# A change to a kernel

A Trainium2 kernel in raw Bass. Each change is traced through the code before it is run; then its result is given, and at the end why.

## The inputs

From the reference program:

~~~python
D_MODEL = 1024
BATCH = 1
SEQ = 512
DEPTH = 2
HEAD_DIM = 64
N_MEM = 256
MEM_HEADS = 4
CROSS_WIDTH = MEM_HEADS * HEAD_DIM
MIX_WIDTH = 12 * HEAD_DIM
ATTN_WIDTH = MIX_WIDTH + CROSS_WIDTH
EPS = 1e-6
NEG = -1e30
MLA_HEADS = 12
MLA_Q_RANK = 384
MLA_KV_RANK = 256
MLA_NOPE = 64
MLA_ROPE = 32
MLA_V = 64
MLA_QK = MLA_NOPE + MLA_ROPE
ROPE_THETA = 10000.0
Q_BLOCK = 128
MLA_IN = MLA_Q_RANK + MLA_KV_RANK + MLA_ROPE + CROSS_WIDTH
SWA_Q_HEADS = 12
SWA_KV_HEADS = 4
SWA_GROUP = SWA_Q_HEADS // SWA_KV_HEADS
WINDOW = 128
SWA_IN = (SWA_Q_HEADS + 2 * SWA_KV_HEADS) * HEAD_DIM + CROSS_WIDTH
D_FF = 4 * D_MODEL
N_MLA_LAYERS = (DEPTH + 1) // 2
N_SWA_LAYERS = DEPTH // 2
DEPTH_2 = 1
CONV_WIDTH_A = D_MODEL // 2
CONV_K = 3
N_HEADS = 8
N_KV_GROUPS = 2
HEADS_PER_GROUP = N_HEADS // N_KV_GROUPS
ATTN_WIDTH_2 = N_HEADS * HEAD_DIM
KV_WIDTH = N_KV_GROUPS * HEAD_DIM
CMP_BLOCK = 32
CMP_STRIDE = 16
SEL_BLOCK = 64
N_SEL = 16
WINDOW_2 = 512
N_NSA_BRANCH = 3
D_FF_2 = 2816
def setup_inputs(seed=0):
    out = dict(first_inputs(seed))
    for name, value in second_inputs(seed + 1).items():
        if name != "x":
            out[name + "_2"] = value
    return out
def setup_inputs(seed=0):
    import zlib
    import numpy as np
    out = dict(_drawn_inputs(seed))
    spreads = {}
    factors = {'attn_norm_g': 5.722,
     'mem_norm_g': 8.0,
     'mla_q_norm_g': 8.0,
     'mla_kv_norm_g': 8.0,
     'swa_sinks': 21.64,
     'norm1_g_2': 3.039,
     'q_norm_g_2': 31.841,
     'k_norm_g_2': 32.543,
     'cmp_k_pe_2': 23.021,
     'cmp_v_pe_2': 31.632,
     'norm2_g_2': 14.154,
     'ffn_conv_b_2': 20.921}
    for name, (base, spread) in spreads.items():
        noise = np.random.default_rng([zlib.crc32(name.encode()), seed]).standard_normal(out[name].shape)
        drawn = base * np.exp(spread * noise) if base else spread * noise
        out[name] = __import__('jax').numpy.asarray(drawn.astype(out[name].dtype))
    for name, factor in factors.items():
        out[name] = (out[name] * factor).astype(out[name].dtype)
    return out
~~~

## The kernel

This version passes the check below. Parts that the changes do not touch are left out, as marked.

~~~python
from contextlib import ExitStack
import numpy as np
import concourse.bass as bass
from concourse import mybir
F32 = mybir.dt.float32
F32R = mybir.dt.float32r
I32 = mybir.dt.int32
ALU = mybir.AluOpType
ACT = mybir.ActivationFunctionType
AXX = mybir.AxisListType.X
P = 128
S = 512
NT = S // P
D = 1024
# ... lines 15 to 21 stand in the diff
ROPE = 32
QK = HD + ROPE
KQ, KKV = 3, 2
NKV = 4
NH2 = 8
NG = 2
CMP = 32
NCMP = (S - CMP) // (CMP // 2) + 1
CH = 8
NCH = 4
FF2 = 22
# ... lines 33 to 39 stand in the diff
TWO_PI_1 = 6.28125
TWO_PI_2 = round((2 * np.pi - TWO_PI_1) * 2 ** 20) / 2 ** 20
TWO_PI_PARTS = [TWO_PI_1, TWO_PI_2, 2 * np.pi - TWO_PI_1 - TWO_PI_2]
PI_MAX = 3.1415925
SCALE = HD ** -0.5
MLA_SCALE = QK ** -0.5
# ... lines 46 to 54 left out
GAIN, NGAIN = columns([
# ... lines 56 to 58 left out
class Plan:
    def __init__(self):
        self.steps, self.tile0, self.out0 = {}, {}, {}
        self.tiles = self.outs = 0
# ... lines 63 to 128 left out
def over(fn, i, n=NCH):
    if isinstance(i, int):
        return fn(i)
    step = fn(1) - fn(0)
    assert all(fn(j) == fn(0) + j * step for j in range(n - 1))
    return i * step + fn(0) if step else fn(0)
class Order:
    def __init__(self, eng, sem):
        self.eng, self.sem, self.n, self.more = eng, sem, 0, 0
    def step(self, ins):
        ins.then_inc(self.sem, 1)
        self.n += 1
    def wait(self):
        self.eng.wait_ge(self.sem, self.more + self.n)
    def then(self, ins):
# ... lines 144 to 158 stand in the diff
    with ctx:
        def tensor(stack, name, shape, dt=F32):
            return stack.enter_context(nc.sbuf_tensor(name, shape, dt))
        X = tensor(ctx, "X", [P, KD, S])
        XH = tensor(ctx, "XH", [P, KD, S], F32R)
        XL = tensor(ctx, "XL", [P, KD, S], F32R)
        RAW = tensor(ctx, "RAW", [P, RING, TW])
        WH = tensor(ctx, "WH", [P, RING, TW], F32R)
        WL = tensor(ctx, "WL", [P, RING, TW], F32R)
        CT = tensor(ctx, "CT", [P, NCONST])
        GV = tensor(ctx, "GV", [P, NGAIN])
        ACC = tensor(ctx, "ACC", [P, S])
# ... lines 171 to 181 stand in the diff
            VM = tensor(block1, "VM", [P, 2, 2, MH * HD])
            PROB1 = tensor(block1, "PROB1", [P, 3, S])
            PT1 = tensor(block1, "PT1", [P, 2, S])
            QX = tensor(block1, "QX", [HD, MH, S])
            with ExitStack() as mla:
                V0 = tensor(mla, "V0", [P, NT, NH * HD])
                COS0 = tensor(mla, "COS0", [P, S])
                SIN0 = tensor(mla, "SIN0", [P, S])
# ... lines 190 to 206 left out
                DT = tensor(mlp, "DT", [P, 2, S])
            with ExitStack() as swa:
                Q1 = tensor(swa, "Q1", [HD, NH, S])
# ... lines 210 to 215 stand in the diff
            YAH = tensor(block2, "YAH", [P, 4, S], F32R)
            YAL = tensor(block2, "YAL", [P, 4, S], F32R)
            with ExitStack() as before:
# ... lines 219 to 228 left out
                with ExitStack() as q_k_v:
                    QN = tensor(q_k_v, "QN", [HD, NH2, S])
                    KN = tensor(q_k_v, "KN", [HD, 2, NG, S])
                    VN = tensor(q_k_v, "VN", [P, NT, 2 * P])
# ... lines 233 to 235 left out
                    GATE = tensor(q_k_v, "GATE", [P, NT, 24])
                    PROB2 = tensor(q_k_v, "PROB2", [P, 2, S])
                    PT2 = tensor(q_k_v, "PT2", [P, 2, S])
# ... lines 239 to 249 left out
        def signal(name):
            if name not in signals:
                signals[name] = ctx.enter_context(nc.semaphore(name))
            return signals[name]
# ... lines 254 to 256 left out
        drained = signal("drained")
# ... lines 258 to 262 left out
        def const(name, a=0, n=1):
            return CT[:, CONST[name] + a:CONST[name] + a + n]
        def gain(name, j=0):
            return GV[:, GAIN[name] + j:GAIN[name] + j + 1]
        IDENT, ONES, TRI = const("ident", 0, P), const("ones", 0, P), const("tri", 0, S)
# ... lines 268 to 274 stand in the diff
        def mix_tile(h, hi=None, lo=None):
            hi, lo = (XH, XL) if hi is None else (hi, lo)
            rows = slice(HD * (h % 2), HD * (h % 2) + HD)
# ... lines 278 to 284 stand in the diff
            units = []
            for h in range(NH):
                g = h // (NH // NKV)
# ... lines 288 to 298 stand in the diff
            for h in range(NH2):
                g = h // (NH2 // NG)
                for b in range(NT):
# ... lines 302 to 322 stand in the diff
            for u in units:
                u.head = h
                h += u.head_end is not None
        IN2 = []
        for o in [0, 1, 2, 3, 4, 5, 6, 7, 11, 15] + list(range(16, 28)):
            IN2.append(("out", o))
            after_out = {4: ("norm", 0), 5: ("rotate", 0), 6: ("norm", 1), 7: ("rotate", 1), 11: ("norm", 2),
                         15: ("rotate", 2), 16: ("norm", 3), 17: ("rotate", 3), 18: ("norm", 4),
# ... lines 331 to 336 left out
        def _(sp):
# ... lines 338 to 350 left out
            for m in range(KD):
                sp.wait_ge(drained, plan.out0["ffn_down"] + m + 1)
# ... lines 353 to 366 left out
        def _(pe):
# ... lines 368 to 371 left out
            def dense(steps_of, i, act, n_tok=S, token_major=(), ready=None, after=None, seen=None):
                seen = set() if seen is None else seen
                tiles_seen = set()
                first = steps_of(0 if not isinstance(i, int) else i)
                o0 = first[0][4]
                for j, (t, c, w, k, o, mark, start, stop) in enumerate(first):
# ... lines 378 to 386 left out
                    bank = BANK[o % RING]
# ... lines 388 to 400 left out
            def sums(norm, tokens=S):
                def step():
                    pe.wait_ge(added, SQUARES0[norm] + NORM_K[norm])
                    for t in range(tokens // P):
                        ins = pe.matmul(BANK[4][:, t:t + 1], ACC[:, blk(t)], ONES[:, 0:1], start=True, stop=True)
                    ins.then_inc(sums_done, 1)
                return step
            def scales(norm, tokens=S):
                def step():
                    n = NORM_NO[norm]
                    if n:
                        pe.wait_ge(scale_used, n)
                    pe.wait_ge(diag_done, n + 1)
                    pe.matmul(BANK[5][:, 0:tokens], ONES, ACC[:, 0:tokens], start=True, stop=True
                              ).then_inc(scale_done, 1)
                return step
            def attention(name, *ready):
                units, prob, pt = ATTENTION[name]
                for sem, value in ready:
                    pe.wait_ge(sem, value)
                n, ns, nt = len(units), len(SCORES), len(TURNED)
                for i in range(n + VALUE_LAG):
                    if i < n:
# ... lines 424 to 430 stand in the diff
                        u = units[j]
# ... lines 432 to 441 stand in the diff
                        u = units[j]
                        pe.wait_ge(signal(name + "_pt"), j + 1)
                        if u.head >= 2 and u.start and (j == 0 or units[j - 1].head != u.head):
                            pe.wait_ge(signal(name + "_lo"), u.head - 1)
                        for kb in range(u.nb):
                            w = min(P, u.nk - kb * P)
                            ins = pe.matmul(BANK[HEAD_OUT[u.head % 2]][0:HD, u.out_cols], u.values[kb],
                                            pt[j % len(pt)][0:w, blk(kb)],
                                            start=u.start and kb == 0, stop=u.stop and kb == u.nb - 1)
                        ins.then_inc(signal(name + "_values"), 1)
# ... lines 452 to 473 left out
            def rotate_key():
                pe.wait_ge(drained, plan.out0["in0"] + 6)
# ... lines 476 to 481 left out
            def rotate_query(h):
                def step():
                    pe.wait_ge(signal("q0_copied"), h + 1)
                    if h >= 2:
                        pe.wait_ge(signal("q0_rotated_read"), h - 1)
                    else:
                        pe.wait_ge(signal("key_placed"), 1)
                    pe.matmul(BANK[6 + h % 2][0:QK, :], const("rot96", 0, QK)[0:QK, :], TMP[0:QK, h % 2, :],
                              start=True, stop=True).then_inc(signal("q0_rotated"), 1)
                return step
            dense(lambda _: plan.steps["up0"], 0,
# ... lines 493 to 495 left out
                  after={14 + h + 1: [rotate_query(h)] for h in range(NH - 1)})
            rotate_query(NH - 1)()
            attention("mla", (drained, plan.out0["wo0"]), (signal("q0_done"), NH))
            dense(lambda _: plan.steps["wo0"], 0, operand(XH, XL), ready=heads_ready("mla"))
            mlp("mlp0")
            dense(lambda _: plan.steps["in1"], 0, operand(XH, XL), token_major={2 + b: b for b in range(NT)},
                  ready=lambda o, k, i: (signal("in1_x_lo"), k + 1, k),
                  after={0: [sums("in1")], 1: [scales("in1")]})
            attention("swa", (drained, plan.out0["wo1"]), (signal("dist_done"), 1))
            dense(lambda _: plan.steps["wo1"], 0, operand(XH, XL), ready=heads_ready("swa"))
            mlp("mlp1")
            sums("final")()
            scales("final")()
            def head_sums(j):
# ... lines 510 to 512 left out
                pe.matmul(BANK[6][:], const("head_ones", 0, P), ACC[:], start=True, stop=True
# ... lines 514 to 545 left out
            for what, j in IN2:
                if what == "out":
                    last = j
                else:
                    step = {"norm": head_sums, "rotate": head_rotate, "compress": compress}[what]
# ... lines 551 to 554 left out
            attention("nsa", (drained, plan.out0["merge"]), (signal("kc_done"), 1), (signal("gate_done"), NT),
# ... lines 556 to 575 left out
        def _(act):
            act.dma_start(CT[:], consts).then_inc(consts_in, 16)
            act.dma_start(GV[:], gains).then_inc(consts_in, 16)
# ... lines 579 to 582 left out
            def hi_part(tile_of, i, n_iter=NCH):
# ... lines 584 to 587 left out
                act.activation(WH[:, slot, :], RAW[:, slot, :], ACT.Copy).then_inc(hi_done, 1)
# ... lines 589 to 598 left out
            def square(norm, m, src, tokens=S):
                g = SQUARES0[norm] + m
                if g:
                    act.wait_ge(added, g)
                act.activation(SQ[:, 0:tokens], src, ACT.Square).then_inc(squared, 1)
            def std(norm, tokens=S):
                act.wait_ge(signal("var_done"), NORM_NO[norm] + 1)
                act.activation(STD[:, 0:tokens // P], VAR[:, 0:tokens // P], ACT.Sqrt).then_inc(std_done, 1)
# ... lines 607 to 623 stand in the diff
                        act.wait_ge(signal(name + "_turned"), j + 1)
                        if j >= len(pt):
                            act.wait_ge(signal(name + "_values"), j - len(pt) + 1)
                        w, cols = min(P, u.nk), u.nb * P
                        act.activation(pt[j % len(pt)][0:w, 0:cols], BANK[TURNED[j % len(TURNED)]][0:w, 0:cols],
                                       ACT.Copy).then_inc(signal(name + "_pt"), 1)
                    j = i - VALUE_LAG - 1
                    if j >= 0 and units[j].head_end:
                        u = units[j]
                        act.wait_ge(signal(name + "_values"), j + 1)
                        act.activation(u.head_end[0], BANK[HEAD_OUT[u.head % 2]][0:HD, :], ACT.Copy
                                       ).then_inc(signal(name + "_hi"), 1)
# ... lines 636 to 698 left out
            for m in range(KD):
                act.wait_ge(signal("mem_scaled"), m + 1)
                act.activation(MH_[:, m, :], TMP[:, m % 2, 0:NMEM], ACT.Copy).then_inc(signal("mem_hi"), 1)
# ... lines 702 to 706 left out
            def c_hi(first, n):
                for j in range(first, first + n):
                    act.wait_ge(signal("c_scaled"), j + 1)
                    act.activation(XH[:, j, :], TMP[:, j % 2, :], ACT.Copy).then_inc(signal("c_hi"), 1)
# ... lines 711 to 727 left out
            act.wait_ge(signal("c_lo"), KKV + KQ)
# ... lines 729 to 737 left out
            attention("mla")
            output_projection("wo0", "mlp0", "mlp0")
            mlp("mlp0", "in1", "attn1", "in1")
            act.dma_start(POSB1[:], pos_rows[0]).then_inc(signal("pos1_in"), 16)
            in1 = plan.out0["in1"]
            keep_ahead(in1)
# ... lines 744 to 749 stand in the diff
            act.dma_start(POSB2[:], pos_rows[1]).then_inc(signal("pos2_in"), 16)
            act.dma_start(W1[:], cmp_w1).then_inc(signal("w_cmp_in"), 16)
            act.dma_start(W2[:], cmp_w2).then_inc(signal("w_cmp_in"), 16)
# ... lines 753 to 764 left out
            def head_square(j):
# ... lines 766 to 770 left out
                act.activation(ACC[:], R32[:, j, :], ACT.Square).then_inc(signal("head_squares"), 1)
            last = 0
            for what, j in IN2:
                if what == "out":
# ... lines 775 to 782 left out
                    if j >= 18 and (j - 16) % 3 == 2:
                        m = (j - 16) // 3
                        act.wait_ge(signal("ya_done"), m + 1)
                        act.activation(YAH[:, m, :], PT2[:, m % 2, :], ACT.Copy).then_inc(signal("ya_hi"), 1)
                elif what == "norm":
                    act.wait_ge(signal("head_var"), j + 1)
                    act.activation(SQ[:], SQ[:], ACT.Sqrt).then_inc(signal("head_std"), 1)
                    if j < 5:
                        head_square(j + 1)
                elif what == "compress" and j == 1:
                    act.wait_ge(signal("cmp_bias"), 1)
                    for x_ in range(2):
                        act.activation(H1[:, x_, 0:2 * NCMP], BANK[4][0:HD, 64 * x_:64 * x_ + 2 * NCMP], ACT.Silu,
                                       bias=CB[0:HD, x_:x_ + 1]).then_inc(signal("cmp_silu"), 1)
                elif what == "compress" and j == 3:
                    act.wait_ge(signal("cmp_var"), 1)
                    act.activation(KC[:, 0:2 * NCMP], KC[:, 0:2 * NCMP], ACT.Sqrt).then_inc(signal("cmp_std"), 1)
            attention("nsa")
            mo = plan.out0["merge"]
            for m in range(KD):
                for g in range(2):
                    keep_ahead(mo + 4 * m + g)
                    act.wait_ge(drained, mo + 4 * m + g + 1)
                    act.activation(TMP[:, g, :], TMP[:, g, :], ACT.Sigmoid).then_inc(signal("merge_gate"), 1)
                keep_ahead(mo + 4 * m + 3)
                act.wait_ge(signal("mix_done"), m + 1)
                act.activation(MIXH[:, m, :], TMP[:, 0, :], ACT.Copy).then_inc(signal("mix_hi"), 1)
            output_projection("wo2", "norm2", "norm2")
            fo = plan.out0["ffn_up"]
            def ffn_body(i, keep, first=False):
                for j in range(2):
# ... lines 814 to 819 left out
                    act.activation(TMP[:, 1, :], TMP[:, 0, :], ACT.Silu, bias=b).then_inc(signal("silu_done"), 1)
                    keep(2 * j + 1)
                    act.wait_ge(signal("h2_done"), over(lambda c: 2 * c + j + 1, i, FF2 // 2 + 1))
                    dst = H2H[:, 2 * i + j, :] if isinstance(i, int) else \
                        H2H[:, bass.ds(i * 2 + j, 1), :].rearrange("p a n -> p (a n)")
                    act.activation(dst, SQ[:], ACT.Copy).then_inc(signal("h2_hi"), 1)
# ... lines 826 to 832 left out
        def _(dve):
            own = Order(dve, signal("dve_own"))
            def add_square(norm, m, tokens=S):
                g = SQUARES0[norm] + m
                dve.wait_ge(squared, g + 1)
                if m == 0:
                    ins = dve.tensor_copy(ACC[:, 0:tokens], SQ[:, 0:tokens])
                else:
# ... lines 841 to 847 stand in the diff
                                  ).then_inc(signal("var_done"), 1)
# ... lines 849 to 855 stand in the diff
            def scale_rows(norm, dst, tokens=S):
                n = NORM_NO[norm]
                dve.wait_ge(scale_done, n + 1)
                dve.tensor_copy(dst[:, 0:tokens], BANK[5][:, 0:tokens]).then_inc(scale_used, 1)
                dve.wait_ge(scale_used, n + 1)
            def x_lo(stage, norm_gain, m):
                dve.wait_ge(signal(stage + "_x_hi"), m + 1)
                dve.scalar_tensor_tensor(XL[:, m, :], X[:, m, :], gain(norm_gain, m), XH[:, m, :].bitcast(F32),
                                         ALU.mult, ALU.subtract).then_inc(signal(stage + "_x_lo"), 1)
# ... lines 865 to 878 stand in the diff
            def angles(pos, posf, inv, angle, turns, cos, sin, done):
                c1 = TWO_PI_PARTS
                own.then(dve.tensor_copy(posf, pos))
                own.then(dve.tensor_scalar(angle, posf, inv, None, ALU.mult))
                for dst, quarter in ((cos, 0.25), (sin, 0.0)):
                    own.then(dve.tensor_scalar(turns, angle, 1.0 / (2 * np.pi), quarter, ALU.mult, ALU.add))
                    own.then(dve.tensor_scalar(turns, turns, MAGIC, -MAGIC, ALU.add, ALU.add))
                    own.then(dve.scalar_tensor_tensor(dst, turns, -c1[0], angle, ALU.mult, ALU.add))
                    own.then(dve.scalar_tensor_tensor(dst, turns, -c1[1], dst, ALU.mult, ALU.add))
                    own.then(dve.scalar_tensor_tensor(dst, turns, -c1[2], dst, ALU.mult, ALU.add))
                    own.then(dve.tensor_scalar(dst, dst, 2 * np.pi * quarter, PI_MAX, ALU.add, ALU.min))
                    dve.tensor_scalar(dst, dst, -PI_MAX, None, ALU.max).then_inc(signal(done), 1)
            def attention(name):
                units, prob, pt = ATTENTION[name]
                n = len(units)
# ... lines 894 to 931 stand in the diff
                        hi, lo = u.head_end
                        dve.wait_ge(signal(name + "_hi"), u.head + 1)
                        dve.tensor_tensor(lo, BANK[HEAD_OUT[u.head % 2]][0:HD, :], hi.bitcast(F32), ALU.subtract
                                          ).then_inc(signal(name + "_lo"), 1)
            def output_projection(stage, norm, x_stage):
                o0 = plan.out0[stage]
                for m in range(KD + 1):
                    if m < KD:
                        bank = output(o0 + m)
                        dve.tensor_tensor(X[:, m, :], X[:, m, :], bank[:], ALU.add).then_inc(drained, 1)
# ... lines 942 to 997 left out
            def c_out(j):
                dve.tensor_tensor(C32[:, j, :], output(in0 + j)[:], RBC[:], ALU.mult).then_inc(drained, 1)
# ... lines 1000 to 1003 left out
            for m in range(KD + 1):
# ... lines 1005 to 1009 left out
                if m >= 1:
                    dve.wait_ge(signal("mem_hi"), m)
                    dve.wait_ge(signal("mem_scaled"), m)
                    dve.tensor_tensor(ML_[:, m - 1, :], TMP[:, (m - 1) % 2, 0:NMEM], MH_[:, m - 1, :].bitcast(F32),
# ... lines 1014 to 1016 left out
            c_out(3)
            c_out(4)
# ... lines 1019 to 1026 stand in the diff
                    if j < first + n:
                        if j >= 2:
                            dve.wait_ge(signal("c_lo"), j - 1)
                        dve.scalar_tensor_tensor(TMP[:, j % 2, :], C32[:, j, :], gain(norm, j - first), ACC[:],
                                                 ALU.mult, ALU.mult).then_inc(signal("c_scaled"), 1)
                    if j > first:
# ... lines 1033 to 1036 left out
            def mem_out(o):
                l, q = o // 4, o % 4
                if q < 2:
                    both_halves(memo + o, KM[:, l, :, :], q)
                else:
                    dve.tensor_copy(VM[:, l, q - 2, :], output(memo + o)[:, 0:MH * HD]).then_inc(drained, 1)
            scale_columns("c_kv", P * KKV)
            scale_rows("c_kv", ACC)
            c_scale("c_kv", 0)
            mem_out(0)
# ... lines 1047 to 1053 stand in the diff
            c_scale("c_q", KKV)
            for o in range(4, 8):
                mem_out(o)
            dve.wait_ge(signal("sines0"), 2)
            own.step(dve.memset(COS0[0:HD, :], 1.0))
            own.then(dve.memset(SIN0[0:HD, :], 0.0))
# ... lines 1060 to 1071 left out
            for b in range(NT):
                dve.tensor_copy(V0[:, b, S:NH * HD], output(up0 + 6 + b)[:, 0:NH * HD - S]).then_inc(drained, 1)
            for b in range(NT):
                dve.tensor_copy(V0[:, b, 0:S], output(up0 + 10 + b)[:]).then_inc(drained, 1)
# ... lines 1076 to 1094 left out
            in1 = plan.out0["in1"]
            scale_columns("in1", D)
            scale_rows("in1", RBC)
            for m in range(2):
                both_halves(in1 + m, K1, m, RBC)
            for b in range(NT):
                dve.tensor_scalar(V1[:, b, :], output(in1 + 2 + b)[:, 0:NKV * HD], RCOL[:, b:b + 1], None, ALU.mult
# ... lines 1102 to 1109 stand in the diff
                                           POSQ[:, b:b + 1], ALU.mult, ALU.add))
            own.wait()
            for b in range(NT):
                lo_ = P if b == 0 else 0
                ins = dve.tensor_tensor(DIST[:, b, lo_:2 * P], DIST[:, b, lo_:2 * P], const("band", lo_, 2 * P - lo_),
                                        ALU.add)
                if b < NT - 1:
# ... lines 1117 to 1126 stand in the diff
            scale_columns("final", D)
            scale_rows("final", RBC)
            for m in range(KD):
                dve.scalar_tensor_tensor(X[:, m, :], X[:, m, :], gain("final", m), RBC[:], ALU.mult, ALU.mult
# ... lines 1131 to 1133 left out
                    x_lo("in2", "norm1", m - 1)
            dve.wait_ge(signal("x_normed"), KD)
            add_square("norm1", KD - 1)
# ... lines 1137 to 1142 stand in the diff
            in2 = plan.out0["in2"]
            def in2_out(o):
                if o == 11 or o == 15:
                    for b in range(NT):
                        bank = output(in2 + o - 3 + b)
                        dst = VN[:, b, :] if o == 11 else GATE[:, b, :]
                        dve.tensor_scalar(dst, bank[:, 0:dst.shape[-1]], RCOL[:, b:b + 1], None, ALU.mult
                                          ).then_inc(drained, 1)
                    return
                bank = output(in2 + o)
                if o < 2:
                    for g in range(NG):
                        rows = slice(HD * g, HD * g + HD)
                        own.step(dve.tensor_tensor(KCS[0:HD, o, g, :], bank[rows, :], RBC[rows, :], ALU.mult))
                        ins = dve.tensor_tensor(KCS[HD:P, o, g, 0:S - 1], bank[rows, 1:S], RBC[rows, 1:S], ALU.mult)
# ... lines 1158 to 1160 left out
                elif o < 8:
                    dve.tensor_tensor(R32[:, o - 2, :], bank[:], RBC[:], ALU.mult).then_inc(drained, 1)
                else:
# ... lines 1164 to 1166 left out
                    dve.tensor_tensor(PROB2[:, (0, 1, 1)[q], :], bank[:], RBC[:], ALU.mult).then_inc(drained, 1)
# ... lines 1168 to 1180 left out
            def convolve(dst, src, tap, done=None):
                own.then(dve.tensor_scalar(dst, src[:, 0:S], tap(0), None, ALU.mult))
                own.then(dve.scalar_tensor_tensor(dst, src[:, 1:S + 1], tap(1), dst, ALU.mult, ALU.add))
                ins = dve.scalar_tensor_tensor(dst, src[:, 2:S + 2], tap(2), dst, ALU.mult, ALU.add)
# ... lines 1185 to 1188 left out
            def head_norm(j):
# ... lines 1190 to 1192 left out
                dve.tensor_scalar(SQ[:], BANK[6][:], 1.0 / HD, EPS, ALU.mult, ALU.add).then_inc(signal("head_var"), 1)
# ... lines 1194 to 1197 left out
            def head_rotated(j):
# ... lines 1199 to 1203 left out
                dve.tensor_tensor(TMP[:, 1, :], BANK[7][:], SIN2[:], ALU.mult).then_inc(signal("head_rotated_read"), 1)
# ... lines 1205 to 1207 left out
                for half in range(2):
                    rows = slice(HD * half, HD * half + HD)
                    dst = KN[:, j, half, :] if j < 2 else QN[:, 2 * (j - 2) + half, :]
                    ins = dve.tensor_tensor(dst, R32[rows, j, :], TMP[rows, 1, :], ALU.add)
# ... lines 1212 to 1214 left out
            def compress(step):
                w = 2 * NCMP
                if step == 1:
                    dve.wait_ge(signal("cmp_hidden"), 1)
                    dve.tensor_copy(CB[0:HD, :], BANK[4][0:HD, 128:130]).then_inc(signal("cmp_bias"), 1)
# ... lines 1220 to 1241 left out
            dve.wait_ge(signal("gate_done"), NT)
            attention("nsa")
            mo = plan.out0["merge"]
            for m in range(KD):
                if m:
                    dve.wait_ge(signal("mix_lo"), m)
                for g in range(2):
                    dve.tensor_tensor(TMP[:, g, :], output(mo + 4 * m + g)[:], RBC[:], ALU.mult).then_inc(drained, 1)
                for g in range(2):
                    bank = output(mo + 4 * m + 2 + g)
                    dve.wait_ge(signal("merge_gate"), 2 * m + g + 1)
                    dve.tensor_tensor(TMP[:, g, :], TMP[:, g, :], bank[:], ALU.mult).then_inc(drained, 1)
                dve.wait_ge(drained, mo + 4 * m + 4)
                dve.tensor_tensor(TMP[:, 0, :], TMP[:, 0, :], TMP[:, 1, :], ALU.add).then_inc(signal("mix_done"), 1)
# ... lines 1256 to 1261 left out
            def ffn_body(i, first=False):
                n_iter = FF2 // 2 + 1
                for j in range(2):
# ... lines 1265 to 1280 left out
                    dve.tensor_tensor(SQ[:], BANK[(fo + 2 * j + 1) % RING][:], RBC[:], ALU.mult).then_inc(drained, 1)
                    dve.wait_ge(drained, over(lambda c: out_of(c, 1) + 1, i, n_iter))
                    dve.wait_ge(signal("silu_done"), over(lambda c: 2 * c + j + 1, i, n_iter))
                    dve.tensor_tensor(SQ[:], SQ[:], TMP[:, 1, :], ALU.mult).then_inc(signal("h2_done"), 1)
# ... lines 1285 to 1289 left out
                    dve.tensor_tensor(lo, SQ[:], hi.bitcast(F32), ALU.subtract).then_inc(signal("h2_lo"), 1)
            own.wait()
# ... lines 1292 to 1298 left out
            for m in range(KD):
                bank = output(plan.out0["ffn_down"] + m)
                dve.tensor_tensor(X[:, m, :], X[:, m, :], bank[:], ALU.add).then_inc(drained, 1)
def units(w, n_k, width=P):
    n = w.shape[1] // width
    return w.reshape(n_k, P, n, width).transpose(2, 0, 1, 3).reshape(n * n_k, P, width)
def tiles(blocks, per_tile):
    n, _, width = blocks.shape
# ... lines 1307 to 1312 left out
def weight_stream(a):
# ... lines 1314 to 1335 left out
    nq, nk = NH * HD, NKV * HD
# ... lines 1337 to 1353 left out
        for half in range(2):
# ... lines 1355 to 1376 left out
    return np.ascontiguousarray(np.concatenate([out[name] for name in GAIN], axis=1))
def constants():
    p, c = np.arange(P)[:, None], np.arange(P)[None, :]
    def rotation(first, half, n):
        r = np.zeros((P, P), np.float32)
        for run in range(first, first + n * 2 * half, 2 * half):
            for d in range(half):
                r[run + half + d, run + d] = -1.0
                r[run + d, run + half + d] = 1.0
        return r
    def inverse_frequencies(half, at):
        f = np.float32(10000.0) ** (-(np.arange(half, dtype=np.float32) * np.float32(2.0)) / np.float32(2 * half))
        return np.where(at >= 0, f.astype(np.float32)[at % half], 0).astype(np.float32)[:, None]
# ... lines 1390 to 1403 stand in the diff
def kernel(**inputs):
    import concourse.bacc as bacc
    from concourse.bass_utils import run_bass_kernel_spmd
    a = {name: np.asarray(v) for name, v in inputs.items()}
    def feature_major(v):
        return np.ascontiguousarray(v[0].T.reshape(KD, P, -1).transpose(1, 0, 2))
    positions = np.stack([a["positions"][0], a["positions_2"][0]])
# ... lines 1411 to 1426 left out
~~~

## The check

Each version is built for the chip and then run in the instruction-level simulator with its race detector on. The run must end, and the outputs must be finite and agree with the reference within bounds. A version can fail by a data race, a semaphore race, a deadlock, NaN or inf, wrong values, a read of memory that it has not written, or a refusal by the build. The simulator fills memory that was never written with NaN and refuses most reads of bytes that still belong to an earlier tile. The race detector takes semaphore waits and drains, with what follows from them, as order. Queue order serves between TensorE's matmuls and transposes, except in the row-tile case below; on another engine it does not order a compute instruction's write after an earlier compute instruction's read, whatever the distance. It also counts as data races, when nothing orders them, two engines on one PSUM bank and 32-partition quadrant, reads included; two matmuls from different row tiles of one tiling mode into one bank and quadrant; and two Pool instructions in which different Q7 cores both read or both write the same 16 partitions, the cores being counted from each operand's start partition. A wait on an engine's compute instruction covers its earlier compute instructions. Most reads of SBUF or PSUM bytes last written under another tensor's name are refused, padding included.

## Change 1, to the kernel above

~~~diff
--- before.py
+++ after.py
@@ -15,7 +15,7 @@
 KD = D // P
 NMEM = 256
 EPS = 1e-6
-NEG = -1e30
+MASKED = 1e30
 HD = 64
 NH = 12
 MH = 4
@@ -33,7 +33,7 @@
 FF2P = 24
 RING = 4
 AHEAD = 3
-TURN_LAG, VALUE_LAG = 3, 5
+TURN_LAG, VALUE_LAG = 4, 6
 UPT = 8
 TW = UPT * P
 MAGIC = float(1.5 * 2 ** 23)
@@ -144,15 +144,17 @@
         self.step(ins)
         self.wait()
 class Unit:
-    def __init__(self, q, k, nk, mask, scale, values, out_cols, start=True, stop=True, head_end=None,
-                 bias=None, sink=None, weight=None):
-        self.q, self.k, self.nk, self.mask, self.scale = q, k, nk, mask, scale
+    def __init__(self, q, k, nk, mask, values, out_cols, start=True, stop=True, head_end=None,
+                 first=0, sink=False, weight=None):
+        self.q, self.k, self.nk, self.mask = q, k, nk, mask
         self.values = values
         self.out_cols = out_cols
         self.start, self.stop = start, stop
         self.head_end = head_end
-        self.bias, self.sink, self.weight = bias, sink, weight
+        self.weight = weight
         self.nb = -(-nk // P)
+        self.keys = slice(first, first + nk)
+        self.terms = slice(first, first + nk + sink)
 def program(nc, stream, gains, consts, x, mem, pos_rows, pos_cols, cmp_w1, cmp_w2, out):
     plan = PLAN
     ctx = ExitStack()
@@ -171,11 +173,11 @@
         SQ = tensor(ctx, "SQ", [P, S])
         TMP = tensor(ctx, "TMP", [P, 2, S])
         RBC = tensor(ctx, "RBC", [P, S])
-        SM = tensor(ctx, "SM", [P, 48])
+        SM = tensor(ctx, "SM", [P, 54])
         POSI = tensor(ctx, "POSI", [P, 2, NT], I32)
         VAR, STD, RCOL, POSQ = SM[:, 0:4], SM[:, 4:8], SM[:, 8:12], SM[:, 12:16]
-        MX, NM, SUM, RS = SM[:, 16:20], SM[:, 20:24], SM[:, 24:28], SM[:, 28:32]
-        SINK8, CB = SM[:, 32:44], SM[:, 44:46]
+        LEAST, SUM, RS = SM[:, 16:24], SM[:, 24:32], SM[:, 32:40]
+        SINK, CB = SM[:, 40:52], SM[:, 52:54]
         BANK = [ctx.enter_context(nc.psum_tensor(f"bank{i}", [P, S], F32)) for i in range(8)]
         with ExitStack() as block1:
             KM = tensor(block1, "KM", [HD, 2, MH, NMEM])
@@ -210,6 +212,7 @@
                 K1 = tensor(swa, "K1", [HD, NKV, S])
                 V1 = tensor(swa, "V1", [P, NT, NKV * HD])
                 DIST = tensor(swa, "DIST", [P, NT, 2 * P])
+                BIAS = tensor(swa, "BIAS", [P, 2, NT, 2 * P + 1])
                 POSB1 = tensor(swa, "POSB1", [P, S], I32)
                 POSF1 = tensor(swa, "POSF1", [P, S])
         with ExitStack() as block2:
@@ -268,7 +271,7 @@
         def blk(t, n=1):
             return slice(t * P, (t + n) * P)
         def cross_units(layer):
-            return [Unit(QX[:, h, blk(b)], KM[:, layer, h, :], NMEM, TRI[:, 0:NMEM], SCALE,
+            return [Unit(QX[:, h, blk(b)], KM[:, layer, h, :], NMEM, TRI[:, 0:NMEM],
                          [VM[:, layer, kb, h * HD:(h + 1) * HD] for kb in range(2)], blk(b),
                          head_end=mix_tile(NH + h) if b == NT - 1 else None)
                     for h in range(MH) for b in range(NT)]
@@ -278,7 +281,7 @@
             return hi[rows, h // 2, :], lo[rows, h // 2, :]
         def mla_units():
             return [Unit(QT0[:, h, blk(b)], KT0[:, h, 0:(b + 1) * P], (b + 1) * P, TRI[:, S - (b + 1) * P:S],
-                         MLA_SCALE, [V0[:, kb, h * HD:(h + 1) * HD] for kb in range(b + 1)], blk(b),
+                         [V0[:, kb, h * HD:(h + 1) * HD] for kb in range(b + 1)], blk(b),
                          head_end=mix_tile(h) if b == NT - 1 else None)
                     for h in range(NH) for b in range(NT)] + cross_units(0)
         def swa_units():
@@ -288,11 +291,11 @@
                 for b in range(NT):
                     kb0 = max(b - 1, 0)
                     nk = (b + 1 - kb0) * P
+                    first = 2 * P - nk
                     units.append(Unit(
-                        Q1[:, h, blk(b)], K1[:, g, kb0 * P:kb0 * P + nk], nk, None, SCALE,
+                        Q1[:, h, blk(b)], K1[:, g, kb0 * P:kb0 * P + nk], nk, BIAS[:, h % 2, b, first:],
                         [V1[:, kb, g * HD:(g + 1) * HD] for kb in range(kb0, b + 1)], blk(b),
-                        head_end=mix_tile(h) if b == NT - 1 else None,
-                        bias=(DIST[:, b, 2 * P - nk:2 * P], const("slopes", h)), sink=SINK8[:, h:h + 1]))
+                        head_end=mix_tile(h) if b == NT - 1 else None, first=first, sink=True))
             return units + cross_units(1)
         def nsa_units():
             units = []
@@ -302,21 +305,21 @@
                     def weight(branch):
                         return GATE[:, b, 3 * h + branch:3 * h + branch + 1]
                     units.append(Unit(QN[:, h, blk(b)], KC[:, g * NCMP:(g + 1) * NCMP], NCMP,
-                                      const("cmp_mask", b * 32, NCMP), SCALE,
+                                      const("cmp_mask", b * 32, NCMP),
                                       [VC[0:NCMP, g * HD:(g + 1) * HD]], blk(b), stop=False, weight=weight(0)))
                     for br in range(2):
                         units.append(Unit(
                             QN[:, h, blk(b)], KN[:, br, g, 0:(b + 1) * P], (b + 1) * P, TRI[:, S - (b + 1) * P:S],
-                            SCALE, [VN[:, kb, br * P + g * HD:br * P + (g + 1) * HD] for kb in range(b + 1)], blk(b),
+                            [VN[:, kb, br * P + g * HD:br * P + (g + 1) * HD] for kb in range(b + 1)], blk(b),
                             start=False, stop=br == 1, weight=weight(1 + br),
                             head_end=mix_tile(h, YBH, YBL) if b == NT - 1 and br == 1 else None))
             return units
         def ring(*tensors):
             return [t[:, j, :] if len(t.shape) == 3 else t[:] for t in tensors
                     for j in range(t.shape[1] if len(t.shape) == 3 else 1)]
-        ATTENTION = {"mla": (mla_units(), ring(PROB1, ACC, SQ), ring(PT1, TMP)),
-                     "swa": (swa_units(), ring(PROB1, ACC, SQ), ring(PT1, TMP)),
-                     "nsa": (nsa_units(), ring(PROB2, ACC, SQ), ring(PT2, TMP))}
+        ATTENTION = {"mla": (mla_units(), ring(PROB1, ACC, SQ), ring(PT1, TMP[:, 0:1, :])),
+                     "swa": (swa_units(), ring(PROB1, ACC, SQ), ring(PT1, TMP[:, 0:1, :])),
+                     "nsa": (nsa_units(), ring(PROB2, ACC, SQ, TMP[:, 1:2, :]), ring(PT2, TMP[:, 0:1, :]))}
         SCORES, TURNED, HEAD_OUT = (0, 1, 2), (3, 4, 7), (5, 6)
         for units, _, _ in ATTENTION.values():
             h = 0
@@ -424,7 +427,7 @@
                         u = units[i]
                         if i >= ns:
                             pe.wait_ge(signal(name + "_biased"), i - ns + 1)
-                        pe.matmul(BANK[SCORES[i % ns]][:, 0:u.nk], u.q, u.k, start=True, stop=True
+                        pe.matmul(BANK[SCORES[i % ns]][:, u.keys], u.q, u.k, start=True, stop=True
                                   ).then_inc(signal(name + "_scores"), 1)
                     j = i - TURN_LAG
                     if 0 <= j < n:
@@ -432,10 +435,10 @@
                         pe.wait_ge(signal(name + "_prob"), j + 1)
                         if j >= nt:
                             pe.wait_ge(signal(name + "_pt"), j - nt + 1)
+                        row = prob[j % len(prob)][:, u.keys]
                         for kb in range(u.nb):
                             w = min(P, u.nk - kb * P)
-                            ins = pe.transpose(BANK[TURNED[j % nt]][0:w, blk(kb)],
-                                               prob[j % len(prob)][:, kb * P:kb * P + w], IDENT)
+                            ins = pe.transpose(BANK[TURNED[j % nt]][0:w, blk(kb)], row[:, kb * P:kb * P + w], IDENT)
                         ins.then_inc(signal(name + "_turned"), 1)
                     j = i - VALUE_LAG
                     if 0 <= j:
@@ -607,17 +610,23 @@
             def x_hi(stage, norm_gain, m):
                 act.activation(XH[:, m, :], X[:, m, :], ACT.Copy, scale=gain(norm_gain, m)
                                ).then_inc(signal(stage + "_x_hi"), 1)
+            def write_bias(h):
+                act.activation(BIAS[:, h % 2, :, 0:2 * P], DIST[:], ACT.Copy, scale=const("slopes", h)
+                               ).then_inc(signal("bias_written"), 1)
+                act.activation(BIAS[:, h % 2, :, 2 * P], ONES[:, 0:NT], ACT.Copy, scale=SINK[:, h:h + 1]
+                               ).then_inc(signal("bias_written"), 1)
             def attention(name):
                 units, prob, pt = ATTENTION[name]
                 n = len(units)
                 for i in range(n + VALUE_LAG + 1):
                     if i < n:
                         u = units[i]
-                        row = prob[i % len(prob)][:, 0:u.nk + (u.sink is not None)]
-                        act.wait_ge(signal(name + "_negmax"), i + 1)
-                        act.activation(row, row, ACT.Exp, scale=u.scale,
-                                       bias=NM[:, i % 4:i % 4 + 1], accum_out=SUM[:, i % 4:i % 4 + 1]
-                                       ).then_inc(signal(name + "_exp"), 1)
+                        row, c = prob[i % len(prob)][:, u.terms], i % 8
+                        act.wait_ge(signal(name + "_biased"), i + 1)
+                        act.activation(row, row, ACT.Exp, scale=-1.0, bias=LEAST[:, c:c + 1],
+                                       accum_out=SUM[:, c:c + 1]).then_inc(signal(name + "_exp"), 1)
+                        if name == "swa" and i % NT == 0 and 1 <= i // NT < NH - 1:
+                            write_bias(i // NT + 1)
                     j = i - TURN_LAG
                     if 0 <= j < n:
                         u = units[j]
@@ -744,6 +753,9 @@
             std("in1")
             for o in range(14):
                 keep_ahead(in1 + o)
+            act.wait_ge(signal("dist_done"), 1)
+            write_bias(0)
+            write_bias(1)
             attention("swa")
             output_projection("wo1", "mlp1", "mlp1")
             mlp("mlp1", "final", None, None)
@@ -841,7 +853,7 @@
                     dve.wait_ge(added, g)
                     ins = dve.tensor_tensor(ACC[:, 0:tokens], ACC[:, 0:tokens], SQ[:, 0:tokens], ALU.add)
                 ins.then_inc(added, 1)
-            def scale_columns(norm, width, tokens=S):
+            def scale_columns(norm, width, tokens=S, factor=1.0):
                 n, nt = NORM_NO[norm], tokens // P
                 dve.wait_ge(sums_done, n + 1)
                 dve.tensor_scalar(VAR[:, 0:nt], BANK[4][:, 0:nt], 1.0 / width, EPS, ALU.mult, ALU.add
@@ -849,7 +861,7 @@
                 dve.wait_ge(std_done, n + 1)
                 own.then(dve.reciprocal(RCOL[:, 0:nt], STD[:, 0:nt]))
                 for t in range(nt):
-                    ins = dve.tensor_scalar(ACC[:, blk(t)], IDENT, RCOL[:, t:t + 1], None, ALU.mult)
+                    ins = dve.tensor_scalar(ACC[:, blk(t)], IDENT, RCOL[:, t:t + 1], factor, ALU.mult, ALU.mult)
                     if t < nt - 1:
                         own.step(ins)
                 ins.then_inc(diag_done, 1)
@@ -865,14 +877,15 @@
             def output(o):
                 dve.wait_ge(products_done, plan.out_mark[o])
                 return BANK[o % RING]
-            def both_halves(o, dst, j, by=None):
+            def both_halves(o, dst, j, by=None, factor=1.0):
                 bank = output(o)
                 for half in range(2):
                     rows = slice(HD * half, HD * half + HD)
                     if by is None:
                         ins = dve.tensor_copy(dst[:, 2 * j + half, :], bank[rows, 0:dst.shape[-1]])
                     else:
-                        ins = dve.tensor_tensor(dst[:, 2 * j + half, :], bank[rows, :], by[rows, :], ALU.mult)
+                        ins = dve.scalar_tensor_tensor(dst[:, 2 * j + half, :], bank[rows, :], factor, by[rows, :],
+                                                       ALU.mult, ALU.mult)
                     if not half:
                         own.step(ins)
                 ins.then_inc(drained, 1)
@@ -894,38 +907,29 @@
                 for i in range(n + VALUE_LAG + 2):
                     if i < n:
                         u = units[i]
-                        c = i % 4
-                        bank, row = BANK[SCORES[i % len(SCORES)]], prob[i % len(prob)]
+                        row = prob[i % len(prob)]
                         dve.wait_ge(signal(name + "_scores"), i + 1)
                         if i >= len(prob):
                             dve.wait_ge(signal(name + "_turned"), i - len(prob) + 1)
-                        if u.bias:
-                            dist, slope = u.bias
-                            dve.scalar_tensor_tensor(row[:, 0:u.nk], dist, slope, bank[:, 0:u.nk],
-                                                     ALU.mult, ALU.add).then_inc(signal(name + "_biased"), 1)
-                            own.step(dve.tensor_copy(row[:, u.nk:u.nk + 1], u.sink))
-                            dve.wait_ge(signal(name + "_biased"), i + 1)
-                            own.wait()
-                            own.then(dve.reduce_max(MX[:, c:c + 1], row[:, 0:u.nk + 1], AXX))
-                        else:
-                            dve.tensor_tensor_reduce(row[:, 0:u.nk], bank[:, 0:u.nk], u.mask, 1.0, -3e38,
-                                                     ALU.add, ALU.max, MX[:, c:c + 1]
-                                                     ).then_inc(signal(name + "_biased"), 1)
-                            dve.wait_ge(signal(name + "_biased"), i + 1)
-                        dve.tensor_scalar(NM[:, c:c + 1], MX[:, c:c + 1], -u.scale, None, ALU.mult
-                                          ).then_inc(signal(name + "_negmax"), 1)
-                    if 1 <= i <= n:
-                        u = units[i - 1]
-                        c = (i - 1) % 4
-                        dve.wait_ge(signal(name + "_exp"), i)
-                        own.then(dve.reciprocal(RS[:, c:c + 1], SUM[:, c:c + 1]))
-                        row = prob[(i - 1) % len(prob)][:, 0:u.nk]
+                        if name == "swa" and i < NH * NT and i % NT == 0:
+                            dve.wait_ge(signal("bias_written"), 2 * (i // NT + 1))
+                        dve.tensor_tensor_reduce(row[:, u.terms], BANK[SCORES[i % len(SCORES)]][:, u.terms], u.mask,
+                                                 1.0, 3e38, ALU.add, ALU.min, LEAST[:, i % 8:i % 8 + 1]
+                                                 ).then_inc(signal(name + "_biased"), 1)
+                    if 2 <= i < n + 2:
+                        u, c = units[i - 2], (i - 2) % 8
+                        row = prob[(i - 2) % len(prob)][:, u.keys]
+                        own.wait()
                         if u.weight is not None:
                             dve.tensor_scalar(row, row, RS[:, c:c + 1], u.weight, ALU.mult, ALU.mult
                                               ).then_inc(signal(name + "_prob"), 1)
                         else:
                             dve.tensor_scalar(row, row, RS[:, c:c + 1], None, ALU.mult
                                               ).then_inc(signal(name + "_prob"), 1)
+                    if 1 <= i <= n:
+                        c = (i - 1) % 8
+                        dve.wait_ge(signal(name + "_exp"), i)
+                        own.step(dve.reciprocal(RS[:, c:c + 1], SUM[:, c:c + 1]))
                     j = i - VALUE_LAG - 2
                     if j >= 0 and units[j].head_end:
                         u = units[j]
@@ -1019,8 +1023,8 @@
             add_square("c_kv", 0)
             add_square("c_kv", 1)
             dve.tensor_tensor(KR[HD:QK, :], output(in0 + 5)[HD:QK, :], RBC[HD:QK, :], ALU.mult).then_inc(drained, 1)
-            both_halves(in0 + 6, QX, 0, RBC)
-            both_halves(in0 + 7, QX, 1, RBC)
+            both_halves(in0 + 6, QX, 0, RBC, -SCALE)
+            both_halves(in0 + 7, QX, 1, RBC, -SCALE)
             def c_scale(norm, first):
                 n = NORM_K[norm]
                 for j in range(first, first + n + 1):
@@ -1047,7 +1051,7 @@
             for j in range(KQ):
                 add_square("c_q", j)
             mem_out(1)
-            scale_columns("c_q", P * KQ)
+            scale_columns("c_q", P * KQ, factor=-MLA_SCALE)
             mem_out(2)
             mem_out(3)
             scale_rows("c_q", ACC)
@@ -1102,8 +1106,9 @@
                                   ).then_inc(drained, 1)
             dve.wait_ge(signal("pos1_in"), 16)
             own.step(dve.tensor_copy(POSQ, POSI[:, 0, :]))
-            own.step(dve.tensor_scalar(SINK8, GV[:, GAIN["sinks"]:GAIN["sinks"] + NH], 1.0 / SCALE, None, ALU.mult))
+            own.step(dve.tensor_scalar(SINK, GV[:, GAIN["sinks"]:GAIN["sinks"] + NH], -1.0, None, ALU.mult))
             own.then(dve.tensor_copy(POSF1[:], POSB1[:]))
+            own.step(dve.memset(DIST[:, 0, 0:P], 0.0))
             for b in range(NT):
                 lo_, k0 = (P, 0) if b == 0 else (0, (b - 1) * P)
                 own.step(dve.tensor_scalar(DIST[:, b, lo_:2 * P], POSF1[:, k0:k0 + 2 * P - lo_], -1.0,
@@ -1117,10 +1122,12 @@
                     own.step(ins)
             ins.then_inc(signal("dist_done"), 1)
             for m in range(6):
-                both_halves(in1 + 6 + m, Q1, m, RBC)
+                both_halves(in1 + 6 + m, Q1, m, RBC, -SCALE)
             for m in range(2):
-                both_halves(in1 + 12 + m, QX, m, RBC)
-            dve.wait_ge(signal("dist_done"), 1)
+                both_halves(in1 + 12 + m, QX, m, RBC, -SCALE)
+            dve.wait_ge(drained, in1 + 14)
+            for b in SCORES:
+                own.then(dve.memset(BANK[b][:, 2 * P:2 * P + 1], 0.0))
             attention("swa")
             output_projection("wo1", "mlp1", "mlp1")
             mlp("mlp1", "final", None, None)
@@ -1137,6 +1144,7 @@
             x_lo("in2", "norm1", KD - 1)
             dve.wait_ge(signal("pos2_in"), 16)
             own.step(dve.memset(UP[:, 0:2], 0.0))
+            own.step(dve.tensor_scalar(gain("q"), gain("q"), -SCALE, None, ALU.mult))
             angles(POSB2[:], POSF2[:], const("inv_nsa"), PROB2[:, 0, :], PROB2[:, 1, :], COS2[:], SIN2[:], "angles2")
             scale_columns("norm1", D)
             scale_rows("norm1", RBC)
@@ -1390,14 +1398,14 @@
     rows = np.arange(P)
     end = np.arange(32) * (CMP // 2) + CMP - 1
     t = np.arange(S).reshape(NT, P).T
-    cmp_mask = np.where((end[None, None, :] <= t[:, :, None]) & (np.arange(32) < NCMP)[None, None, :], 0, NEG)
+    cmp_mask = np.where((end[None, None, :] <= t[:, :, None]) & (np.arange(32) < NCMP)[None, None, :], 0, MASKED)
     out = {
-        "tri": np.concatenate([np.zeros((P, S - P)), np.where(c <= p, 0, NEG)], axis=1),
+        "tri": np.concatenate([np.zeros((P, S - P)), np.where(c <= p, 0, MASKED)], axis=1),
         "ident": np.eye(P), "ones": np.ones((P, P)), "rot96": rotation(HD, ROPE // 2, 1),
         "head_ones": p // HD == c // HD, "rot128": rotation(0, HD // 2, 2),
-        "band": np.concatenate([np.where(c > p, 0, -NEG), np.where(c <= p, 0, -NEG)], axis=1),
+        "band": np.concatenate([np.where(c > p, 0, MASKED), np.where(c <= p, 0, MASKED)], axis=1),
         "cmp_mask": cmp_mask.reshape(P, NT * 32), "cmp_valid": t >= CMP - 1,
-        "slopes": np.broadcast_to(-8.0 * 2.0 ** (-8.0 * (np.arange(NH) + 1.0) / NH), (P, NH)),
+        "slopes": np.broadcast_to(2.0 ** (-8.0 * (np.arange(NH) + 1.0) / NH), (P, NH)),
         "inv_mla": inverse_frequencies(ROPE // 2, np.where((rows >= HD) & (rows < QK), (rows - HD) % (ROPE // 2), -1)),
         "inv_nsa": inverse_frequencies(HD // 2, rows % (HD // 2))}
     return np.ascontiguousarray(np.concatenate([out[name].astype(np.float32) for name in CONST], axis=1))
~~~

### Trace

1. Hunks in order.
- `NEG` becomes `MASKED = 1e30`; lags become 4, 6.
- `Unit` gains `keys` and `terms` (keys plus one sink column).
- `SM` grows to 54 columns; `LEAST`, `SUM`, `RS` get 8 slots each.
- New `BIAS` [P, 2, 4, 257] in the `swa` scope.
- Unit builders drop `scale`; swa mask is `BIAS[:, h % 2, b, first:]`.
- Rings: pt becomes 3 deep; nsa prob becomes 5 deep with `TMP[:, 1]`.
- PE scores go to `u.keys`; transposes read `row` at `u.keys`.
- ACT: `write_bias` (semaphore `bias_written`), Exp with `scale=-1.0`, two prologue calls.
- DVE: `factor` in `scale_columns`, `both_halves`; new attention loop with `ALU.min`.
- `SINK`, memset of `DIST[:, 0, 0:P]`, memsets of `BANK[0..2][:, 256]`, `gain("q")` scaled in place.
- The `tri` and `cmp_mask` constants change sign; slopes lose the factor -8.

2. Is the arithmetic kept? Queries carry `-SCALE`, so the bank holds -logit. `ALU.add` with the mask and `ALU.min` give `LEAST` = -max. Exp computes exp(-row + LEAST) = exp(logit - max). Old swa logit: SCALE·(qk - 8·slope·dist) = SCALE·qk - slope·dist; its negation is -SCALE·qk + slope·dist, which matches `BIAS` = slope·`DIST`. The band adds 1e30 times a slope of at least 2^-8, finite. Sink column: bank 0.0 plus `SINK` = -sink, correct. For c_q, `factor` enters the diagonal in `ACC`, then `scale_rows("c_q", ACC)`, and the up-projection and rotation are linear. A fully masked compressed row gives row = 1e30 everywhere, Exp of 0, as before. The values agree.

3. Shapes of swa units. b=0: nk=128, first=128, keys 128:256, terms 128:257, mask width 129. b=1..3: nk=256, first=0, terms 0:257, mask width 257. Cross units: keys 0:256, `sink` False adds 0. All fit.

4. Who writes bank column 256? `dve.memset(BANK[b][:, 2 * P:2 * P + 1], 0.0)`, fp32, legal for VectorE. Can it meet a matmul? PE's `attention("swa", (drained, plan.out0["wo1"]), ...)` waits for `drained` at `wo1`'s first output. Outputs of in1 number 2+4+6+2 = 14, so that value is in1+14, reached by the last `both_halves`. DVE then passes `dve.wait_ge(drained, in1 + 14)` and issues the memsets. PE passes its wait on the same increment and issues `pe.matmul(BANK[0][:, u.keys], ...)` for i=0, then banks 1 and 2 for i=1, 2, none with a wait since `i >= ns` is false. The memsets increment only `dve_own`, which PE never waits on in the printed lines. `dist_done` was incremented earlier still. So the memset of `BANK[0][:, 256]` and the matmul into `BANK[0][:, 128:256]` are unordered, on the same bank and all four quadrants. The Trainium skill, "PSUM — Partial Sum Buffer", states that two engines on one bank and quadrant collide even on disjoint columns. The check counts that as a data race. The same holds for banks 1 and 2. Lines 424 to 427 are printed in the diff context and hold no further wait. This is an unordered PSUM conflict on every build.

5. What runs before swa: mla attention, prob ring of 5 (PROB1×3, ACC, SQ), pt ring of 3.
- DVE trip i writes row i after `_turned` ≥ i-4; PE transposes unit j at trip j+4 after `_prob` ≥ j+1, which DVE gives at trip j+2. Trip 5 waits for `_turned` ≥ 1, PE trip 4. PE trip 4 needs `_biased` ≥ 2 and `_prob` ≥ 1, both earlier. PE scores of trip 5 follow the transpose of trip 4. No cycle.
- ACT trip i copies pt for j=i-4, waiting for `_values` ≥ j-2. PE issues values of unit j-3 at trip j+3, after the transpose of j-1; it needs `_pt` ≥ j-2, from an earlier ACT trip. The transpose of j at PE trip j+4 needs `_prob` ≥ j+1, which needs `_exp` of j, ACT trip j. No cycle.
- `_lo`: PE values of head h first unit j wait for `_lo` ≥ h-1, head h-2's end, unit j-5. DVE issues it at trip j-5+8 = j+3, needing scores j+3, PE trip j+3 < j+6. `_hi` comes at ACT trip j+2. Closed.
- Last trips: DVE runs to n+7, j = n-1; ACT to n+6, j = n-1; PE to n+5, j = n-1. All reached.

6. Slot reuse of `LEAST`, `SUM`, `RS` (8 deep).
- `LEAST[c]` rewritten at DVE trip i, last read by Exp i-8; DVE waited for `_exp` ≥ i-1 at trip i-1. Ordered.
- `SUM[c]` rewritten by Exp i after `_biased` ≥ i+1, which covers the reciprocal of unit i-8.
- `RS[c]` for unit i-1 is rewritten by DVE after the read of unit i-9 at trip i-7. `own.wait()` at trip i covers the reciprocal of trip i-1 and all earlier DVE work. The read of `RS` follows `own.wait()` too.
- The normalising write to row i-2 follows the `_exp` ≥ i-1 wait of trip i-1.
- Row rewrite: `_turned` follows `_prob`. Across attentions the projection waits lie between. These close.

7. `BIAS` double buffer. `write_bias(2)` is issued at ACT trip 4 after `_biased` ≥ 5, which covers the reads of slot 0 by units 0 to 3. Trip 40 writes head 11 into slot 1 after units 36 to 39. DVE waits for 2, 4, ..., 24; ACT gives 4 + 10·2 = 24. Each even value comes from one engine in order. `DIST` and `SINK` are read after `dist_done`, which covers the earlier DVE writes, the `DIST[:, 0, 0:P]` memset included. Write after write on ACT is covered through `_biased`. Sound.

8. Build matters. `scalar_tensor_tensor` in `both_halves` takes one PSUM input and one SBUF input, as the old `tensor_tensor` did. `BIAS` adds 2·4·257·4 = 8224 bytes per partition in the `swa` scope; the sibling scopes are partly left out, so the total cannot be formed. Whether `BIAS` aliases a tensor still live from `mlp` depends on lines left out; its first write follows `dist_done`, late in DVE order.

9. Remaining places. The in-place scaling of `gain("q")` uses `own.step`, followed by `own.then` in `angles`; its readers are in lines left out. `TMP[:, 1]` as nsa prob slot 4 is written by DVE after `head_rotated` reads on the same engine; waits on `_exp` and `own.wait()` in trips 1 to 3 cover those. These come after swa in any case.

10. Weighing. The mla stage traces clean, with no deadlock in the new lags. The first fault met is step 4: the three `dve.memset(BANK[b]...)` against PE's first three score matmuls, both released by `drained` ≥ in1+14 with nothing between them. It is structural, independent of schedule for the detector. A refusal for space is possible but unsupported by printed lines. The forecast is a data race, a PSUM bank conflict at the start of swa attention.

Verdict before the run: it fails with a data race (chance of passing: 8 in 100).

### Result

The version failed with a data race.

~~~text
PsumBankConflict: PSUM bank conflict (core 0): PE WRITE(bank0) and the earlier DVE WRITE(bank0) both use PSUM bank 0, partitions 0-31, and nothing orders them: the earlier instruction is DVE instruction #684 and engine PE is only synchronized with DVE instructions through #683.
Prior Instruction I-13173 : DVE Memset wait:S[drained]>=128 out=[dt.float32@bank0_set+256:[[512, 128], [1, 1]]] mode=Const constant=0  update:S[dve_own]++1
Current Instruction I-3490 :  PE Matmult wait:S[dist_done]>=1 out=[dt.float32@bank0_set+128:[[512, 128], [1, 128]]] in=[dt.float32@K1_set:[[2048, 64], [1, 128]], dt.float32@Q1_set:[[6144, 64], [1, 128]]] start_tensor_calc=True stop_tensor_calc=True tile_size=(64, 128) tile_position=(0, 0)  update:S[swa_scores]++1
~~~

## Trying a fix

Step 4 found this: DVE Memset #684 zeroes column 256 of bank0, while PE's Matmult writes bank0 from column 128, ordered only through #683, the last increment of `drained` to 128. The memsets must precede that increment; banks 1 and 2 need the same.

~~~diff
--- before.py
+++ after.py
@@ -1124,9 +1124,9 @@
             for m in range(6):
                 both_halves(in1 + 6 + m, Q1, m, RBC, -SCALE)
-            for m in range(2):
-                both_halves(in1 + 12 + m, QX, m, RBC, -SCALE)
-            dve.wait_ge(drained, in1 + 14)
+            both_halves(in1 + 12, QX, 0, RBC, -SCALE)
+            dve.wait_ge(drained, in1 + 13)
             for b in SCORES:
                 own.then(dve.memset(BANK[b][:, 2 * P:2 * P + 1], 0.0))
+            both_halves(in1 + 13, QX, 1, RBC, -SCALE)
             attention("swa")
             output_projection("wo1", "mlp1", "mlp1")
~~~

`in1` is 114, so outputs 124, 125 and 126 are the last in banks 0, 1 and 2, and output 127 uses bank 3. The wait for 127 covers their reads before the memsets; the final increment to 128 then releases PE after all three. No semaphore count changes and the wait is already reachable. The remaining risk is a hidden fault in the swa bias buffer or the nsa rings, partly in left-out lines. Chance of passing: 84 in 100.

The patched version passed the check.

The run confirms that the order closes the reported conflict and that the check finds no second fault; the patched version was not run on a chip. The patch is a cure: all three memsets now precede the increment that PE waits for. "The memsets must precede that increment" is too strong, since a PE wait on a semaphore raised by the memsets would also serve.

## Why change 1 failed

The deciding rule, stated in the Trainium skill, "PSUM — Partial Sum Buffer", is that two engines on one bank and 32-partition quadrant at the same time collide even on different columns. Before the change DVE wrote nothing into the score banks: the sink was copied into the SBUF row, and DVE's last accesses to those banks were reads that `drained` covered.

A chip would be exposed too, where the two writes overlap in time (not run): that page reports a collision error and a mostly dropped VectorE write, which would likely leave the sink column unzeroed.

The trace in hindsight. Step 4 decided it and named the reported pair.

Step 4 inferred `plan.out0["wo1"]` = in1+14 from the count 2+4+6+2, the plan being left out; the message's synchronization point, one instruction before the memset, agrees. Steps 8 and 9 rested on left-out lines. The version ran, so `BIAS` fits. The patched version changes neither the `BIAS` placement nor the `gain("q")` scaling, so the check accepts both. Its repair covers banks 1 and 2 as well; the message names only bank 0.

To carry over. When a change adds a VectorE write into a PSUM bank that a matmul writes next, check that TensorE waits, directly or through another engine, on an increment from that write or from a later VectorE compute instruction or drain. A semaphore increment that releases both engines orders neither, and disjoint columns of one bank and quadrant still collide.
